# A change to a kernel

A Trainium2 kernel in raw Bass. Each change is traced through the code before it is run; then its result is given, and at the end why.

## The inputs

From the reference program:

~~~python
D_MODEL = 1024
BATCH = 1
SEQ = 256
DEPTH = 1
GRID_W = 64
CTX_LEN = 256
HEAD_DIM = 64
ROPE_THETA = 10000.0
NORM_EPS = 1e-6
Q_BLOCK = 128
DIFF_HEADS = 4
DIFF_V_DIM = 2 * HEAD_DIM
DIFF_WIDTH = DIFF_HEADS * DIFF_V_DIM
GQA_Q_HEADS = 8
GQA_KV_HEADS = 2
GQA_GROUP = GQA_Q_HEADS // GQA_KV_HEADS
GQA_WIDTH = GQA_Q_HEADS * HEAD_DIM
MIX_WIDTH = DIFF_WIDTH + GQA_WIDTH
GQA_KV_WIDTH = GQA_KV_HEADS * HEAD_DIM
IN_COLS = 3 * DIFF_WIDTH + GQA_WIDTH + 2 * GQA_KV_WIDTH
_IN_SPLITS = (DIFF_WIDTH, 2 * DIFF_WIDTH, 3 * DIFF_WIDTH,
              3 * DIFF_WIDTH + GQA_WIDTH, 3 * DIFF_WIDTH + GQA_WIDTH + GQA_KV_WIDTH)
PEER_HEADS = 8
PEER_N_KEYS = 128
PEER_N_EXPERTS = PEER_N_KEYS * PEER_N_KEYS
PEER_QUERY_DIM = 256
PEER_HALF = PEER_QUERY_DIM // 2
PEER_TOPK = 16
PEER_CHUNK = 128
DEPTH_2 = 2
MIX_WIDTH_2 = D_MODEL
FOURIER_WIDTH = MIX_WIDTH_2 // 2
N_HEADS = (MIX_WIDTH_2 - FOURIER_WIDTH) // HEAD_DIM
N_KV_HEADS = 2
KV_GROUP = N_HEADS // N_KV_HEADS
BLOCK = 128
def setup_inputs(seed=0):
    out = dict(first_inputs(seed))
    for name, value in second_inputs(seed + 1).items():
        if name != "x":
            out[name + "_2"] = value
    return out
def setup_inputs(seed=0):
    import zlib
    import numpy as np
    out = dict(_drawn_inputs(seed))
    spreads = {}
    factors = {'norm1_g': 8.0,
     'norm2_g': 8.0,
     'diff_lq1': 8.0,
     'diff_lq2': 3.224,
     'diff_subln_g': 7.713,
     'gqa_q_norm_g': 8.0,
     'gqa_k_norm_g': 8.0,
     'peer_wq': 3.511,
     'peer_subkeys': 3.488,
     'peer_u': 3.946,
     'peer_v': 3.521,
     'norm1_2': 3.694,
     'b_fourier_2': 3.774,
     'q_norm_2': 8.0,
     'k_norm_2': 8.0,
     'sink_2': 8.0,
     'g_fourier_out_2': 6.167,
     'g_attn_out_2': 5.327,
     'norm2_2': 5.524,
     'conv_b_2': 5.462}
    for name, (base, spread) in spreads.items():
        noise = np.random.default_rng([zlib.crc32(name.encode()), seed]).standard_normal(out[name].shape)
        drawn = base * np.exp(spread * noise) if base else spread * noise
        out[name] = __import__('jax').numpy.asarray(drawn.astype(out[name].dtype))
    for name, factor in factors.items():
        out[name] = (out[name] * factor).astype(out[name].dtype)
    return out
~~~

## The kernel

This version passes the check below. Parts that the changes do not touch are left out, as marked.

~~~python
from contextlib import ExitStack
import numpy as np
import concourse.bass as bass
from concourse import mybir
F32 = mybir.dt.float32
F32R = mybir.dt.float32r
U32 = mybir.dt.uint32
ALU = mybir.AluOpType
ACT = mybir.ActivationFunctionType
AX = mybir.AxisListType
P = 128
D = 1024
S = 256
NC = S // P
KD = D // P
# ... lines 16 to 21 left out
PH = 8
TOPK = 16
NKEY = 128
# ... lines 25 to 29 left out
RING = 4
SLOT = 4096
MOD_A = 4
MOD_B = 6
MOD_C = 2
IN1 = 5
OUT1 = 2
OUT_AT = MOD_A + IN1 + MOD_B
B1_SLOTS = OUT_AT + OUT1 + MOD_C
MODS = MOD_A + MOD_B + MOD_C
# ... lines 40 to 47 left out
assert LSLOTS % RING == 0
# ... lines 49 to 55 left out
def slot_end(j):
    return sum(n for i, n in SPLIT if i <= j)
P_O, P_UP, P_DOWN = slot_end(2), slot_end(6), slot_end(6 + UP)
# ... lines 59 to 66 stand in the diff
LPAR = dict(n1=8, n2=8, qn=64, kn=64, sink=8, gmix=8, bf=512, conv=FT * 8)
def offsets(widths):
    out, at = {}, 0
# ... lines 70 to 83 left out
class Chain:
    def __init__(self, eng, sem, passed):
        self.eng, self.sem, self.passed, self.base, self.n = eng, sem, passed, 0, 0
    def run(self, ins, settle=False):
        ins.then_inc(self.sem, 1)
        self.n += 1
        self.eng.wait_ge(self.sem, self.base + self.n)
        if settle:
            self.eng.sem_inc(self.passed, 1)
    def enter(self, var, per):
        self.start, self.per = self.base + self.n, per
        self.base, self.n = self.start + var * per, 0
# ... lines 96 to 102 stand in the diff
        def sem(name):
            return stack.enter_context(nc.semaphore(name))
        ring = sb("ring", [P, RING, SLOT])
        with nc.sbuf_tensor("arena", [P, 82 * 256], F32) as arena, nc.sbuf_tensor("hT", [P, KD, S], F32) as hT, \
                nc.sbuf_tensor("skb", [P, 2 * PH * NKEY], F32) as skb, nc.sbuf_tensor("wqb", [P, KD, 256], F32) as wqb:
            pass
        arena_r = sb("arena_r", [P, 82 * 256], F32R)
        hH = sb("hH", [P, KD, S], F32R)
        skb_r = sb("skb_r", [P, 2 * PH * NKEY], F32R)
        wqb_r = sb("wqb_r", [P, KD * 256], F32R)
        sil4 = sb("sil4", [P, KD, 4], F32R)
        xr = sb("xr", [P, NC, D])
        cst = sb("cst", [P, CW])
        lps = sb("lps", [P, LAYERS, LW])
# ... lines 117 to 124 stand in the diff
        ps = stack.enter_context(nc.psum_tensor("ps", [P, 8, 512], F32))
        def area(kb, *shape, of=arena):
            n = int(np.prod(shape))
            a = of[:, kb * 256:kb * 256 + n]
            if len(shape) == 2:
                return a.rearrange("p (a b) -> p a b", a=shape[0])
            if len(shape) == 3:
                return a.rearrange("p (a b c) -> p a b c", a=shape[0], b=shape[1])
            return a
# ... lines 134 to 139 left out
        ident = con("ident")
# ... lines 141 to 170 left out
        oL = area(0, KD, S, of=arena_r)
        wHo = [area(kb, PIECE, of=arena_r) for kb in (8, 22, 32)]
        wLo = [area(kb, PIECE, of=arena_r) for kb in (12, 26, 36)]
# ... lines 174 to 188 stand in the diff
        kraw2 = area(16, NC, 128)
        qrow2 = area(17, NC, 512)
        krow2 = area(21, NC, 128)
# ... lines 192 to 213 left out
        junk = area(28, D)
# ... lines 215 to 219 left out
        ss = small(32)
# ... lines 221 to 233 left out
        prob = sb("prob", [P, 2, TOPK])
        dots = sb("dots", [P, 2, TOPK])
        gel = sb("gel", [P, 2, TOPK])
        wts = sb("wts", [P, 2, TOPK])
        pz = sb("pz", [P, 2, 4])
# ... lines 239 to 241 left out
        pick = sb("pick", [P, 2, TOPK])
# ... lines 243 to 251 left out
        slot_in = [sem(f"slot_in{i}") for i in range(RING)]
        act_step, dve_step, passed, pool_passed = sem("act_step"), sem("dve_step"), sem("passed"), sem("pool_passed")
        fills = sem("fills")
        silu_exp, silu_ready = sem("silu_exp"), sem("silu_ready")
        mod_used, modrow_out, modcol_done, mod_out, modA_ready = (sem(n) for n in (
            "mod_used", "modrow_out", "modcol_done", "mod_out", "modA_ready"))
# ... lines 258 to 267 left out
        pt_done, pt_act, pt_dve, pv_done, pv_out = (sem(n) for n in ("pt_done", "pt_act", "pt_dve", "pv_done", "pv_out"))
        gd_ready, gb_done, gb_out = sem("gd_ready"), sem("gb_done"), sem("gb_out")
        o_tile, o_hi, o_lo = sem("o_tile"), sem("o_hi"), sem("o_lo")
# ... lines 271 to 281 stand in the diff
        l_rows, lproj_out, l_qk = (sem(n) for n in ("l_rows", "lproj_out", "l_qk"))
        w_hi, w_lo, piece_used = sem("w_hi"), sem("w_lo"), sem("piece_used")
        stile_done, hi_out, lo_out = sem("stile_done"), sem("hi_out"), sem("lo_out")
# ... lines 285 to 291 left out
        block = stack.enter_context(nc.Block())
        def slot(n):
            return ring[:, n % RING, :].rearrange("p (k n) -> p k n", k=KD)
        def lslot(j):
            return ring[:, (B1_SLOTS + j) % RING, :]
        def wait_slot(eng, n):
            eng.wait_ge(slot_in[n % RING], 16 * (n // RING + 1))
        def wait_lslot(eng, l, j):
            n = B1_SLOTS + j
            eng.wait_ge(slot_in[n % RING], l * (16 * LSLOTS // RING) + 16 * (n // RING + 1))
# ... lines 302 to 312 left out
        def leave(eng, ops, g0, parity, off=0):
            for i, parts in enumerate(ops):
# ... lines 315 to 318 left out
                for dst, lo, hi, scale, bias in parts:
                    src = ps[:, g % TB, lo:hi]
                    if parity == 0:
                        if bias is not None:
                            last = nc.scalar.activation(dst, src, ACT.Identity, bias=bias, scale=scale)
                        elif scale is not None:
                            last = nc.scalar.activation(dst, src, ACT.Copy, scale=scale)
                        else:
                            last = nc.scalar.activation(dst, src, ACT.Copy)
                    elif bias is not None:
                        last = nc.vector.tensor_scalar(dst, src, scale, bias, ALU.mult, ALU.add)
                    elif scale is not None:
                        last = nc.vector.tensor_scalar(dst, src, scale, None, ALU.mult)
                    else:
                        last = nc.vector.tensor_copy(dst, src)
                last.then_inc(tile_act if parity == 0 else tile_dve, 1)
# ... lines 335 to 341 stand in the diff
            for p in pieces:
                if p >= 4 * MOD_B:
                    continue
                if p % 4 == 0:
                    wait_slot(act, MOD_A + IN1 + p // 4)
                if p >= PIECES:
                    act.wait_ge(m_used, p - PIECES + 1)
                nc.scalar.activation(wHm[p % PIECES], mod_raw(p), ACT.Copy).then_inc(m_hi, 1)
        def mod_rest(dve, *pieces):
            for p in pieces:
                if p >= 4 * MOD_B:
# ... lines 353 to 356 left out
        def row_tiles(rows, n=NC):
            return [[rows[:, j, k * P:(k + 1) * P] for j in range(n)] for k in range(KD)]
# ... lines 359 to 364 left out
        def in_high(act, *pieces):
            for p in pieces:
                b, q = IN_AT[p]
                if q == 0:
                    wait_slot(act, MOD_A + b)
                if p >= PIECES:
                    act.wait_ge(in_used, p - PIECES + 1)
                nc.scalar.activation(wH1[p % PIECES], in_raw(p), ACT.Copy).then_inc(in_hi, 1)
# ... lines 373 to 382 left out
        def out_high(act, *pieces):
            for p in pieces:
# ... lines 385 to 388 left out
                nc.scalar.activation(wHo[p % PIECES], out_raw(p), ACT.Copy).then_inc(wo_hi, 1)
        def out_rest(dve, *pieces):
            for p in pieces:
                dve.wait_ge(wo_hi, p + 1)
                nc.vector.tensor_tensor(wLo[p % PIECES], out_raw(p), wHo[p % PIECES].bitcast(F32), ALU.subtract)\
                    .then_inc(wo_lo, 1)
# ... lines 395 to 404 left out
        def weight_high(act, l, *pieces):
            for p in pieces:
# ... lines 407 to 411 left out
                nc.scalar.activation(wH[p % PIECES], piece_raw(p), ACT.Copy).then_inc(w_hi, 1)
# ... lines 413 to 417 left out
        def tiles_high(act, l, g0, dst, gain):
            for k in range(KD):
                act.wait_ge(stile_done, l * S_TILES + g0 + k + 1)
                nc.scalar.activation(dst[:, k, :], ps[:, k % TB, 0:S], ACT.Copy, scale=gain[:, k:k + 1]).then_inc(hi_out, 1)
# ... lines 422 to 428 left out
        def act_pt(act, m):
# ... lines 430 to 432 left out
            nc.scalar.activation(PT[:, m % 2, 0, :], ps[:, 4, :], ACT.Copy).then_inc(pt_act, 1)
# ... lines 434 to 454 left out
        def _(sp):
            head = CO["lam"][0]
            sp.dma_start(cst[:, 0:head], const[:, 0:head]).then_inc(const_in, 16)
            def b1_used(n):
                if n < MOD_A:
                    sp.wait_ge(mod_used, n + 1)
                elif n < MOD_A + IN1:
                    sp.wait_ge(in_lo, in_end(n - MOD_A))
                elif n < OUT_AT:
                    sp.wait_ge(m_lo, 4 * (n - MOD_A - IN1 + 1))
                else:
                    sp.wait_ge(wo_lo, 4 * (n - OUT_AT + 1))
            def l_used(l, j):
                if j == 3:
                    sp.wait_ge(yt_done, l * 4 + 4)
                elif j == 4:
                    sp.wait_ge(l_yf, l * 2 + 2)
                else:
                    sp.wait_ge(w_lo, l * PL + slot_end(j))
            def load_layer(l, j):
                n = B1_SLOTS + j
                w = 2048 if j in HALF_SLOTS else SLOT
                src = lw[l, j, :, 0:w] if isinstance(l, int) else \
                    lw[bass.ds(l, 1), j, :, 0:w].rearrange("a p n -> (a p) n")
                sp.dma_start(ring[:, n % RING, 0:w], src).then_inc(slot_in[n % RING], 16)
            for n in range(B1_SLOTS):
                if n >= RING:
                    b1_used(n - RING)
                w = 2048 if n == MOD_A + 1 else SLOT
                sp.dma_start(ring[:, n % RING, 0:w], b1w[n, :, 0:w]).then_inc(slot_in[n % RING], 16)
                if n == 1:
                    sp.dma_start(ctxr, ctx.rearrange("(c p) d -> p c d", p=P)).then_inc(ctx_in, 16)
                    sp.dma_start(xr[:, :, :], x.rearrange("(c p) d -> p c d", p=P)).then_inc(x_in, 16)
                if n == 3:
                    sp.dma_start(cst[:, head:CW], const[:, head:CW]).then_inc(const2_in, 16)
            sp.dma_start(lps[:, :, :], lpar.rearrange("l p n -> p l n")).then_inc(lpar_in, 16)
            sp.wait_ge(modcol_done, MOD_A + MOD_B)
            sp.dma_start(wqb[:, :, :], wq[0, :, :].rearrange("p (k n) -> p k n", k=KD)).then_inc(wq_in, 16)
            sp.wait_ge(in_used, IP)
            sp.dma_start(skb[:, :], sk).then_inc(sk_in, 16)
            with sp.Fori(1, PH) as h:
# ... lines 496 to 505 stand in the diff
                    l_used(l, j - RING)
                    load_layer(l, j)
                for j in range(RING):
                    l_used(l, LSLOTS - RING + j)
                    load_layer(l + 1, j)
            for j in range(RING, LSLOTS):
                l_used(LAYERS - 1, j - RING)
                load_layer(LAYERS - 1, j)
            sp.wait_ge(l_x, LAYERS + 1)
            sp.dma_start(out.rearrange("(c p) d -> p c d", p=P), xr[:, :, :]).then_inc(out_done, 16)
            sp.wait_ge(out_done, 16)
        @block.gpsimd
# ... lines 518 to 556 stand in the diff
            def mod_rows(i, bank):
                n = i if i < MOD_A else i + IN1 + OUT1
                wait_slot(pe, n)
# ... lines 560 to 562 left out
                last.then_inc(mod_used, 1)
# ... lines 564 to 572 left out
            def mod_cols(i, bank):
                pe.wait_ge(modrow_out, i + 1)
                for jj in range(4):
                    last = nc.tensor.matmul(ps[:, bank, 2 * jj:2 * jj + 2], mod_row(i)[:, jj * P:(jj + 1) * P],
                                            con("sum4")[0:4, :] if mod_split(i) else ident[0:2, 0:2], start=True, stop=True)
                last.then_inc(modcol_done, 1)
# ... lines 579 to 587 left out
            pe.wait_ge(mod_out, MOD_A - 2)
# ... lines 589 to 596 left out
            pe.wait_ge(mod_out, MOD_A)
# ... lines 598 to 703 left out
            for p in range(4 * OUT1):
# ... lines 705 to 707 left out
                pe.wait_ge(wo_lo, p + 1)
# ... lines 709 to 724 left out
            def keys(h):
                pe.wait_ge(wq_in, 16 * h + 16)
                for s in range(2):
                    for k in range(KD):
                        last = nc.tensor.matmul(ps[:, 0, s * S:(s + 1) * S], wqb[:, k, s * P:(s + 1) * P], hT[:, k, :],
# ... lines 730 to 732 left out
                if not (isinstance(h, int) and h == 0):
                    pe.wait_ge(topk_read, 2 * h)
                for c in range(NC):
                    for s in range(2):
                        at = (2 * c + s) * NKEY
                        key = skT[:, 2 * h + s, :] if isinstance(h, int) else \
                            skT[:, bass.ds(2 * h + s, 1), :].rearrange("p a n -> p (a n)")
                        last = nc.tensor.matmul(ps[:, 1, at:at + NKEY], qTs[:, s, c * P:(c + 1) * P], key,
                                                start=True, stop=True)
# ... lines 742 to 754 stand in the diff
                    pe.wait_ge(row_out, t - 1)
                for k in range(4):
                    last = nc.tensor.transpose(ps[:, 2 + t % 2, k * P:(k + 1) * P],
                                               hT[:, 4 * (t % 2) + k, (t // 2) * P:(t // 2 + 1) * P], ident)
# ... lines 759 to 765 left out
            for i in range(MOD_A + MOD_B, MODS):
                mod_rows(i, 2)
                mod_cols(i, 3 - i % 2)
            with pe.Fori(0, PH - 2) as i:
                experts(i * 2, 0)
                experts(i * 2 + 1, 1)
                keys(i + 2)
            experts(STAGES - 4, 0)
            experts(STAGES - 3, 1)
            pe.wait_ge(gd_ready, 2)
            for k in range(8):
                last = nc.tensor.matmul(ps[:, 2 + k // 4, (k % 4) * P:(k % 4 + 1) * P], ones, diag2[:, k, :],
                                        start=True, stop=True)
            last.then_inc(gb_done, 1)
            experts(STAGES - 2, 0, close=True)
            experts(STAGES - 1, 1, close=True)
            pe.wait_ge(gb_out, 2)
            with pe.Fori(0, LAYERS) as l:
                off = l * (L_TILES // 2)
                def drained(g):
                    pe.wait_ge(tile_act, off + (T_BASE + g) // 2)
# ... lines 787 to 791 left out
                def split_tiles(g0, rows, halves=1):
                    for k in range(KD):
# ... lines 794 to 796 left out
                        for c in range(NC):
                            last = nc.tensor.matmul(ps[:, k % TB, c * P:(c + 1) * P], rows[:, c, k * P:(k + 1) * P],
                                                    scale_diag[:, halves * c + k * halves // KD, :], start=True, stop=True)
                        last.then_inc(stile_done, 1)
                def products(p, triples):
                    pe.wait_ge(w_lo, l * PL + p + 1)
                    for dst, ah, al, cols_, first, end in triples:
                        nc.tensor.matmul(dst, ah, wH[p % PIECES][:, cols_], start=first, stop=False, skip_group_check=True)
                        nc.tensor.matmul(dst, ah, wL[p % PIECES][:, cols_], start=False, stop=False, skip_group_check=True)
                        last = nc.tensor.matmul(dst, al, wH[p % PIECES][:, cols_], start=False, stop=end,
                                                skip_group_check=True)
                    last.then_inc(piece_used, 1)
# ... lines 809 to 918 left out
                for k in range(FT):
                    pe.wait_ge(act_ready, l * FT + k + 1)
                    products(P_DOWN + k, [
                        (ps[:, 4 + 2 * n + c, :], actH[:, k, c * P:(c + 1) * P], actL[:, k, c * P:(c + 1) * P],
                         slice(n * 512, (n + 1) * 512), k == 0, k == FT - 1) for c in range(NC) for n in range(2)])
                pe.wait_ge(dn_out, 4 * l + 4)
        @block.scalar
        def _(act):
            chain = Chain(act, act_step, passed)
            act.wait_ge(const_in, 16)
            nc.scalar.activation(silu, con("c2").rearrange("p (k v) -> p k v", v=2), ACT.Exp, scale=-1.0)\
# ... lines 930 to 938 stand in the diff
                nc.scalar.activation(root[:, 0:n], inv[:, 0:n], ACT.Sqrt).then_inc(root_done, 1)
            def mod_row_out(i, bank):
                if mod_split(i):
# ... lines 942 to 948 stand in the diff
            squares(ctxr, ss, 0)
            act.wait_ge(x_in, 16)
            squares(xr, ss, 2)
            act.sem_inc(sq_done, 1)
            roots(4, 1)
            for i in range(MOD_A):
# ... lines 955 to 957 left out
            for k in range(KD):
                act.wait_ge(n1_done, k + 1)
                for v in range(2):
                    half = slice((1 - v) * S, (2 - v) * S)
                    last = nc.scalar.activation(hH1[:, k, half], ps[:, k % TB, half], ACT.Identity,
                                                bias=modc[:, k, v:v + 1], scale=scA[:, k, v:v + 1])
                last.then_inc(n1_hi, 1)
            in_high(act, 1, 2, 3, 4, 5, 6)
            def rows_out(b, j):
                src = ps[:, IN_BANK[b] + j, :]
                if b == 0:
                    nc.scalar.activation(krow[:, j, 0:512], src, ACT.Copy).then_inc(proj_act, 1)
                elif b == 1:
                    nc.scalar.activation(gkraw[:, j, :], src[:, 0:128], ACT.Copy)
                    nc.scalar.activation(vrow[:, j, 512:640], src[:, 128:256], ACT.Copy).then_inc(proj_act, 1)
                elif b == 2:
                    nc.scalar.activation(gqraw[:, j - 2, :], src, ACT.Copy).then_inc(proj_act, 1)
                else:
                    nc.scalar.activation(vrow[:, j, 0:512], src, ACT.Copy).then_inc(proj_act, 1)
# ... lines 977 to 988 left out
            nc.scalar.activation(sqq, gqraw, ACT.Square).then_inc(sq_done, 1)
# ... lines 990 to 1002 left out
            for m, (c, t) in enumerate(units()):
# ... lines 1004 to 1006 left out
                for s in range(2):
                    nc.scalar.activation(E[:, m % 2, s, :], ps[:, 2 * (m % 2) + s, :], ACT.Exp,
                                         bias=nmx[:, m % 2, s:s + 1], scale=HD ** -0.5,
                                         accum_out=zs[:, m % 2, s:s + 1]).then_inc(exp_done, 1)
# ... lines 1011 to 1018 left out
            nc.scalar.activation(E[:, 0, :, :], orow[:, :, 0:512], ACT.Square).then_inc(sq_done, 1)
# ... lines 1020 to 1022 left out
            for k in range(KD):
                act.wait_ge(o_tile, k + 1)
                src = ps[:, k % TB, 0:S]
                if k < DIFF:
                    ins = nc.scalar.activation(oH[:, k, :], src, ACT.Copy, scale=con("subg"))
                else:
                    ins = nc.scalar.activation(oH[:, k, :], src, ACT.Copy)
                ins.then_inc(o_hi, 1)
            out_high(act, *range(2, 4 * OUT1))
            act.wait_ge(wo_out, 3)
            squares(xr, ss, 0, 1)
            act.sem_inc(sq_done, 1)
            roots(2, 4)
            leave(act, ops_norm2(), T_NORM2, 0)
            def query_out(h):
                act.wait_ge(q_done, h + 1)
                if not (isinstance(h, int) and h == 0):
                    act.wait_ge(s_done, h)
                nc.scalar.activation(qTs[:, :, :], ps[:, 0, :].rearrange("p (s n) -> p s n", s=2), ACT.Copy)\
                    .then_inc(q_out, 1)
            def softmax(n, c):
# ... lines 1044 to 1058 stand in the diff
                nc.scalar.activation(hrow[:, t // 2, (t % 2) * 512:(t % 2) * 512 + 512], ps[:, 2 + t % 2, :], ACT.Copy)\
                    .then_inc(row_out, 1)
            query_out(1)
            mod_row_out(MOD_A + MOD_B, 2)
# ... lines 1063 to 1089 stand in the diff
                off = l * (L_TILES // 2)
                chain.enter(l, 9)
                table(ACT.Sqrt)
                act.wait_ge(l_x, l + 1)
                squares(xr, ss, 0, 1)
                act.sem_inc(sq_done, 1)
# ... lines 1096 to 1100 left out
                for b in range(3):
# ... lines 1102 to 1104 left out
                    for c in range(NC):
                        src = ps[:, 4 + (2 * b + c) % 4, :]
                        if b == 0:
                            nc.scalar.activation(qraw2[:, c, :], src, ACT.Copy).then_inc(lproj_out, 1)
                        elif b == 1:
                            nc.scalar.activation(kraw2[:, c, :], src[:, 0:128], ACT.Copy)
                            nc.scalar.activation(vrow2[:, c, :], src[:, 128:256], ACT.Copy).then_inc(lproj_out, 1)
                        else:
                            nc.scalar.activation(urow[:, c, :], src, ACT.Copy).then_inc(lproj_out, 1)
                    if b == 1:
                        act.wait_ge(lproj_out, l * 6 + 4)
                        nc.scalar.activation(sqk2, kraw2, ACT.Square)
                        nc.scalar.activation(sqq2, qraw2, ACT.Square).then_inc(sq_done, 1)
# ... lines 1118 to 1120 left out
                def mix_square(c, half):
                    return nc.scalar.activation(junk_l, mixr[:, c, half * 512:(half + 1) * 512], ACT.Square,
                                                accum_out=ss[:, 2 * c + half:2 * c + half + 1])
                leave(act, ops_at(), T_BASE + L_AT, 0, off)
                leave(act, ops_lqk(), T_BASE + L_QK, 0, off)
                for m in range(8):
# ... lines 1127 to 1135 left out
                    if m < 4:
                        act.wait_ge(yt_done, l * 4 + m + 1)
                        nc.scalar.activation(yT[:, m, :], ps[:, 5, 0:S], ACT.Copy).then_inc(yt_out, 1)
# ... lines 1139 to 1143 left out
                    nc.scalar.activation(PT2[:, m % 2, :], ps[:, 6 + m % 2, :], ACT.Copy).then_inc(l_pto, 1)
# ... lines 1145 to 1159 left out
                act.sem_inc(sq_done, 1)
# ... lines 1161 to 1170 left out
                def act_high(ft):
                    act.wait_ge(act_prod, l * FT + ft + 1)
                    nc.scalar.activation(actH[:, ft, :], sig[:, ft % 2, :], ACT.Copy).then_inc(act_hi, 1)
# ... lines 1174 to 1193 left out
        def _(dve):
# ... lines 1195 to 1197 left out
            def variance(n, width):
                run(V.tensor_scalar(mean[:, 0:n], ss[:, 0:n], 1.0 / width, EPS, ALU.mult, ALU.add))
                V.reciprocal(inv[:, 0:n], mean[:, 0:n]).then_inc(var_ready, 1)
            def newton(n, call):
# ... lines 1202 to 1204 left out
                run(V.tensor_scalar(tmp[:, 0:n], tmp[:, 0:n], -0.5, 1.5, ALU.mult, ALU.add))
                run(V.tensor_tensor(rstd[:, 0:n], root[:, 0:n], tmp[:, 0:n], ALU.mult))
            def rotate(dst, src, cos, sin, nh, parts, t):
# ... lines 1208 to 1219 left out
                else:
                    s3 = src.rearrange("p (h s d) -> p h s d", s=2, d=half)
                    d3 = t[1][:, 0:w].rearrange("p (h s d) -> p h s d", s=2, d=half)
                    n3 = sin.rearrange("p (s d) -> p s d", s=2)
                    for s in range(2):
# ... lines 1225 to 1232 stand in the diff
            run(V.reciprocal(silu, silu))
            V.tensor_tensor(sil2, silu, con("c2").rearrange("p (k v) -> p k v", v=2), ALU.mult).then_inc(silu_ready, 1)
            dve.wait_ge(silu_ready, 1)
# ... lines 1236 to 1239 left out
            variance(4, D)
            newton(4, 1)
            for j in range(4):
                src = ctxr[:, j, :] if j < 2 else xr[:, j - 2, :]
# ... lines 1244 to 1246 left out
            def mod_bias(i, bank):
                dve.wait_ge(modcol_done, i + 1)
                V.tensor_tensor(modc[:, 4 * i:4 * i + 4, :], ps[:, bank, 0:8].rearrange("p (j v) -> p j v", v=2),
                                bm[:, 4 * i:4 * i + 4, :], ALU.add).then_inc(mod_out, 1)
            for i in range(MOD_A):
                mod_bias(i, 6 + i % 2)
            dve.wait_ge(mod_out, MOD_A)
            run(V.tensor_scalar(scA, modc[:, 8:16, :], 1.0, None, ALU.add))
# ... lines 1255 to 1270 left out
            V.reduce_sum(lam[:, 2:4], hot[:, 0:128].rearrange("p (a b) -> p a b", a=2), axis=AX.X).then_inc(lam_sum, 1)
# ... lines 1272 to 1290 left out
            dve.sem_inc(qk_ready, 1)
# ... lines 1292 to 1301 left out
            def attn_probs(m):
# ... lines 1303 to 1315 left out
                else:
                    dve.sem_inc(probs_ready, 1)
# ... lines 1318 to 1350 left out
            dve.wait_ge(mod_out, MOD_A + MOD_B)
# ... lines 1352 to 1369 left out
            for k in range(KD):
                dve.wait_ge(o_hi, k + 1)
                src, high = ps[:, k % TB, 0:S], oH[:, k, :].bitcast(F32)
                if k < DIFF:
                    ins = V.scalar_tensor_tensor(oL[:, k, :], src, con("subg"), high, ALU.mult, ALU.subtract)
                else:
                    ins = V.tensor_tensor(oL[:, k, :], src, high, ALU.subtract)
                ins.then_inc(o_lo, 1)
# ... lines 1378 to 1382 left out
            def gated(row, banks, call0):
                for i, (c, n, bank) in enumerate(banks):
# ... lines 1385 to 1387 left out
                    V.tensor_tensor(dst, dst, t, ALU.add).then_inc(wo_out, 1)
# ... lines 1389 to 1408 left out
            def topk(n, h, c):
                dve.wait_ge(s_done, h + 1)
                dve.sem_inc(passed, 1)
                for s in range(2):
                    top16(sval[:, s, :], sidx[:, s, :], ps[:, 1, (2 * c + s) * NKEY:(2 * c + s + 1) * NKEY])
                dve.sem_inc(topk_read, 1)
                c3 = cand.rearrange("p (a b) -> p a b", a=TOPK)
                run(V.tensor_tensor(c3, sval[:, 0, :].unsqueeze(2).broadcast_to([P, TOPK, TOPK]),
                                    sval[:, 1, :].unsqueeze(1).broadcast_to([P, TOPK, TOPK]), ALU.add), settle=True)
                top16(best[:, c, :], pos[:, 0, :], cand)
                V.tensor_scalar(pz[:, c, 0:1], best[:, c, 0:1], -1.0, None, ALU.mult).then_inc(best_ready, 1)
# ... lines 1420 to 1423 left out
                h3 = hot.rearrange("p (k a) -> p k a", a=TOPK)
                h4 = hot.rearrange("p (s k a) -> p s k a", s=2, a=TOPK)
                run(V.tensor_tensor(h3, posf[:, :, :].rearrange("p s k -> p (s k)").unsqueeze(2).broadcast_to([P, 32, TOPK]),
# ... lines 1427 to 1480 stand in the diff
            variance(2, D)
            newton(2, 5)
            for c in range(NC):
                run(V.scalar_tensor_tensor(xr[:, c, :], xr[:, c, :], rstd[:, c:c + 1], con("fg"), ALU.mult, ALU.mult))
# ... lines 1485 to 1488 left out
            dve.sem_inc(l_x, 1)
            with dve.Fori(0, LAYERS) as l:
                off = l * (L_TILES // 2)
                chain.enter(l, LAYER_STEPS)
                def normed(call):
                    square_of_chunk1()
                    if call == 6:
                        V.tensor_copy(lp[:, :], lps[:, bass.ds(l, 1), :].rearrange("p a n -> p (a n)")).then_inc(l_par, 1)
                    dve.wait_ge(sq_done, l * 4 + call)
                    variance(2, D)
                    newton(2, l * 4 + call)
                    for c in range(NC):
                        last = V.tensor_scalar(scale_diag[:, c, :], ident, rstd[:, c:c + 1], None, ALU.mult)
# ... lines 1502 to 1525 left out
                def lrows(m):
# ... lines 1527 to 1532 left out
                    if m in (4, 6):
                        n = m // 2 - 2
                        dve.wait_ge(l_yf, 2 * l + n + 1)
                        V.tensor_tensor(mixr[:, n, 0:512], ps[:, 5, :], lpv("bf"), ALU.add).then_inc(l_yfo, 1)
# ... lines 1537 to 1573 left out
                for i in range(4):
# ... lines 1575 to 1577 left out
                    V.tensor_tensor(dst, dst, ps[:, 4 + i, :], ALU.add).then_inc(l_oo, 1)
# ... lines 1579 to 1592 left out
                for ft in range(FT):
                    for t in range(2):
# ... lines 1595 to 1599 left out
                        V.scalar_tensor_tensor(cx[:, 0:S - 1], hx[:, 1:S], cv[:, ft, 4 * t + 2:4 * t + 3], cx[:, 0:S - 1],
                                               ALU.mult, ALU.add).then_inc(up_conv, 1)
# ... lines 1602 to 1612 left out
                for i in range(4):
                    dst = xr[:, i % 2, (i // 2) * 512:(i // 2 + 1) * 512]
                    V.tensor_tensor(dst, dst, ps[:, 4 + i, :], ALU.add).then_inc(dn_out, 1)
                dve.wait_ge(dn_out, 4 * l + 4)
                dve.sem_inc(l_x, 1)
# ... lines 1618 to 1634 left out
def kernel(**inp):
# ... lines 1636 to 1642 left out
    def rows(vec):
# ... lines 1644 to 1661 left out
    const = dict(
        ident=np.eye(P, dtype=np.float32),
# ... lines 1664 to 1672 left out
    const = np.ascontiguousarray(np.concatenate([const[n] for n in CONST], axis=1))
# ... lines 1674 to 1678 left out
    b1w = np.stack([slot_of(m) for m in mods[:MOD_A] + [ktiles(parts[n]) for n in ("dk", "kv", "gq", "dv", "dq")]
                    + mods[MOD_A:MOD_A + MOD_B] + [ktiles(wout[:, i * 512:(i + 1) * 512]) for i in range(OUT1)]
                    + mods[MOD_A + MOD_B:]])
    wq = np.stack([ktiles(a["peer_wq"][0][:, h * 256:(h + 1) * 256]) for h in range(PH)])
    sk = np.ascontiguousarray(a["peer_subkeys"][0].reshape(2 * PH, NKEY, P).transpose(2, 0, 1).reshape(P, -1))
    lw, lpar = [], []
    for l in range(LAYERS):
        w2 = a["w_in_2"][l]
        wo = a["w_o_2"][l]
        wo = np.concatenate([wo[0:FW], swap_heads(wo[FW:], 0)], axis=0)
        up, down = a["w_up_2"][l], a["w_down_2"][l]
        s = [ktiles(swap_heads(w2[:, FW:FW + 512], 1)), ktiles(w2[:, FW + 512:]), ktiles(w2[:, 0:FW])]
        s.append(np.concatenate([ktiles(cd), ktiles(-sd)], axis=1))
        s.append(ktiles(a["w_fourier_2"][l]))
        s += [ktiles(wo[:, i * 512:(i + 1) * 512]) for i in range(2)]
        for j in range(UP):
            s.append(np.concatenate([ktiles(up[:, at:at + P]) for i in range(2) for at in
                                     (j * 256 + i * P, FF + j * 256 + i * P)], axis=1))
        s += [ktiles(down[j * 512:(j + 1) * 512]) for j in range(DOWN)]
        lw.append(np.stack([slot_of(m) for m in s]))
        cw, cb = a["conv_w_2"][l], a["conv_b_2"][l]
        taps = np.concatenate([cw, cb[None]], axis=0).reshape(4, 2, FT, P).transpose(3, 2, 1, 0).reshape(P, -1)
        lpar.append(np.concatenate([
            cols(a["norm1_2"][l]), cols(a["norm2_2"][l]), rows(a["q_norm_2"][l]), rows(a["k_norm_2"][l]),
            rows(swap_heads(a["sink_2"][l], 0)),
# ... lines 1704 to 1710 stand in the diff
    out = nc.dram_tensor("out_x", (S, D), F32, kind="ExternalOutput").ap()
    program(nc, *args, out)
    r = run_bass_kernel_spmd(nc, [arrays], core_ids=[0])
    return r.results[0]["out_x"].reshape(1, S, D)
~~~

## The check

Each version is built for the chip and then run in the instruction-level simulator with its race detector on. The run must end, and the outputs must be finite and agree with the reference within bounds. A version can fail by a data race, a semaphore race, a deadlock, NaN or inf, wrong values, a read of memory that it has not written, or a refusal by the build. The simulator fills memory that was never written with NaN and refuses most reads of bytes that still belong to an earlier tile.

## Change 1, to the kernel above

~~~diff
--- before.py
+++ after.py
@@ -59,8 +59,8 @@
 assert PL % PIECES == 0
 S_NORM1, S_MIX, S_NORM2 = 0, 8, 16
 S_TILES = 24
-UR = 8
-VR = 8
+NS = 16
+GROUP = 4
 STAGES = NC * PH
 CONST = dict(ident=128, c2=16, bmod=48, n1g=8, n2g=8, subg=1, lam=256, gqn=64, gkn=64,
              cos1=128, sin1=128, cos2=128, sin2=128, iota=16, mask=512, dfts=1024, fg=1024, sum4=2)
@@ -96,7 +96,7 @@
     def leave(self, trips):
         assert self.n == self.per, f"{self.n} steps, {self.per} declared"
         self.base, self.n = self.start + trips * self.per, 0
-def program(nc, x, ctx, const, lpar, b1w, wq, sk, u, v, lw, out):
+def program(nc, x, ctx, const, lpar, b1w, wq, sk, uv, lw, out):
     with ExitStack() as stack:
         def sb(name, shape, dt=F32):
             return stack.enter_context(nc.sbuf_tensor(name, shape, dt))
@@ -117,8 +117,7 @@
         lp = sb("lp", [P, LW])
         modrow = wqb[:, 0:4, :].rearrange("p a b -> p (a b)").rearrange("p (a b) -> p a b", a=2)
         sm = sb("sm", [P, 512])
-        ids_u = sb("ids_u", [P, 2, TOPK], U32)
-        ids_v = sb("ids_v", [P, 2, TOPK], U32)
+        ids = sb("ids", [P, 2, TOPK], U32)
         pos = sb("pos", [P, 2, TOPK], U32)
         sidx = sb("sidx", [P, 2, TOPK], U32)
         wk = sb("wk", [P, 2 * P])
@@ -174,15 +173,17 @@
         g1b = area(68, D)
         diag1 = area(72, 8, P)
         xn2 = area(0, NC, D)
-        row_ring = [ring[:, (B1_SLOTS + i) % RING, j * D:(j + 1) * D] for i in range(RING) for j in range(SLOT // D)]
-        urows, vrows = row_ring[0:UR], row_ring[UR:UR + VR]
-        diag = area(58, 4, P)
-        qTs = area(60, 2, S)
+        pairs_at = [ring[:, (B1_SLOTS + i) % RING, j * 2 * D:(j + 1) * 2 * D] for i in range(RING) for j in range(2)] \
+            + [area(8 * i, 2 * D) for i in range(NS - 2 * RING)]
+        urows, vrows = [a[:, 0:D] for a in pairs_at], [a[:, D:2 * D] for a in pairs_at]
         hrow = area(64, NC, D)
-        modrow_c = area(0, 2, 512)
+        diag = area(72, 4, P)
+        qTs = area(74, 2, S)
+        modrow_c = area(80, 512)
         skT = skb[:, :].rearrange("p (h n) -> p h n", n=NKEY)
-        g2b = area(0, D)
-        diag2 = area(4, 8, P)
+        g2b = wqb[:, 0:4, :].rearrange("p a b -> p (a b)")
+        diag2 = wqb[:, 4:8, :].rearrange("p a b -> p (a b)").rearrange("p (a b) -> p a b", a=8)
+        junk_h = hrow[:, 0, :]
         scale_diag = area(16, 4, P)
         urow = area(8, NC, FW)
         qraw2 = area(12, NC, 512)
@@ -271,11 +272,10 @@
         wo_hi, wo_lo, wo_used, wo_out = sem("wo_hi"), sem("wo_lo"), sem("wo_used"), sem("wo_out")
         row_done, row_out = sem("row_done"), sem("row_out")
         q_done, q_out, s_done, topk_read = sem("q_done"), sem("q_out"), sem("s_done"), sem("topk_read")
-        idu_ready, idv_ready = sem("idu_ready"), sem("idv_ready")
+        ids_ready = sem("ids_ready")
         best_ready, prob_done = sem("best_ready"), sem("prob_done")
-        u_in = [sem(f"u_in{i}") for i in range(UR)]
-        v_in = [sem(f"v_in{i}") for i in range(VR)]
-        u_free, v_free = sem("u_free"), sem("v_free")
+        pair_in = [sem(f"pair_in{i}") for i in range(NS)]
+        pair_free = sem("pair_free")
         dots_ready, gelu_done, w_ready = sem("dots_ready"), sem("gelu_done"), sem("w_ready")
         diag_ready = sem("diag_ready")
         x_final = sem("x_final")
@@ -335,7 +335,9 @@
         def mod_split(i):
             return MOD_A <= i < MOD_A + MOD_B
         def mod_row(i):
-            return (modrow if i < MOD_A + MOD_B else modrow_c)[0:4 if mod_split(i) else 2, i % 2, :]
+            if i >= MOD_A + MOD_B:
+                return modrow_c[0:2, :]
+            return modrow[0:4 if mod_split(i) else 2, i % 2, :]
         def mod_raw(p):
             return ring[:, (MOD_A + IN1 + p // 4) % RING, (p % 4) * PIECE:(p % 4 + 1) * PIECE]
         def mod_high(act, *pieces):
@@ -496,10 +498,8 @@
                 sp.wait_ge(q_done, h)
                 sp.dma_start(wqb[:, :, :], wq[bass.ds(h, 1), :, :].rearrange("a p (k n) -> (a p) k n", k=KD))\
                     .then_inc(wq_in, 16)
-            sp.wait_ge(v_free, 16 * STAGES + VR - 8)
             for j in range(RING):
-                if j == 2:
-                    sp.wait_ge(v_free, 16 * STAGES + VR)
+                sp.wait_ge(pair_free, NS + TOPK * (STAGES - 1) + 2 * j + 2)
                 load_layer(0, j)
             with sp.Fori(0, LAYERS - 1) as l:
                 for j in range(RING, LSLOTS):
@@ -518,39 +518,29 @@
         def _(pool):
             nc.gpsimd.memset(zero, 0.0).then_inc(fills, 1)
             nc.gpsimd.memset(ones, 1.0).then_inc(fills, 1)
-            def gather_u(n, c, k):
-                pool.wait_ge(u_free, 16 * n + k + 1)
+            def gather(n, c, k):
+                pool.wait_ge(pair_free, TOPK * n + k + 1)
                 pool.sem_inc(pool_passed, 1)
-                pool.indirect_dma_start(urows[k % UR], None, u,
-                                        bass.IndirectOffsetOnAxis(ap=ids_u[:, c, k:k + 1], axis=0))\
-                    .then_inc(u_in[k % UR], 16)
-            def gather_v(n, c, k):
-                pool.wait_ge(v_free, 16 * n + k + 1)
+                pool.indirect_dma_start(pairs_at[k], None, uv,
+                                        bass.IndirectOffsetOnAxis(ap=ids[:, c, k:k + 1], axis=0))\
+                    .then_inc(pair_in[k], 16)
+            def stage(n, c):
+                pool.wait_ge(ids_ready, n + 1)
                 pool.sem_inc(pool_passed, 1)
-                pool.indirect_dma_start(vrows[k % VR], None, v,
-                                        bass.IndirectOffsetOnAxis(ap=ids_v[:, c, k:k + 1], axis=0))\
-                    .then_inc(v_in[k % VR], 16)
-            def stage(n, c, with_u=True, with_v=True):
-                if with_u:
-                    pool.wait_ge(idu_ready, n + 1)
+                for k in range(TOPK):
+                    gather(n, c, k)
+            pool.wait_ge(wo_lo, 4 * OUT1)
+            pool.wait_ge(ids_ready, 1)
+            pool.sem_inc(pool_passed, 1)
+            for k in range(TOPK):
+                if k == 4:
+                    pool.wait_ge(mod_used, MOD_A + MOD_C)
                     pool.sem_inc(pool_passed, 1)
-                for k in range(TOPK):
-                    if with_u:
-                        gather_u(n, c, k)
-                    if with_v:
-                        if k == 0:
-                            pool.wait_ge(idv_ready, n)
-                            pool.sem_inc(pool_passed, 1)
-                        gather_v(n - 1, 1 - c, k)
-            pool.wait_ge(wo_lo, 4 * OUT1)
-            stage(0, 0, with_v=False)
-            pool.wait_ge(mod_used, MOD_A + MOD_C)
-            pool.sem_inc(pool_passed, 1)
-            with pool.Fori(0, PH - 1) as i:
+                gather(0, 0, k)
+            stage(1, 1)
+            with pool.Fori(1, PH) as i:
+                stage(i * 2, 0)
                 stage(i * 2 + 1, 1)
-                stage(i * 2 + 2, 0)
-            stage(STAGES - 1, 1)
-            stage(STAGES, 0, with_u=False)
         @block.tensor
         def _(pe):
             pe.wait_ge(const_in, 16)
@@ -742,13 +732,12 @@
                 last.then_inc(s_done, 1)
             def experts(n, c, close=False):
                 for k in range(TOPK):
-                    pe.wait_ge(diag_ready, 16 * n + k + 1)
-                    pe.wait_ge(v_in[k % VR], 32 * n + 16 * (k // VR) + 16)
+                    pe.wait_ge(diag_ready, TOPK * n + k + 1)
                     for b in range(2):
                         last = nc.tensor.matmul(ps[:, 4 + 2 * c + b, :], diag[:, k % 4, :],
-                                                vrows[k % VR][:, b * 512:(b + 1) * 512], start=False,
+                                                vrows[k][:, b * 512:(b + 1) * 512], start=False,
                                                 stop=(close and k == TOPK - 1), skip_group_check=True)
-                    last.then_inc(v_free, 1)
+                    last.then_inc(pair_free, 1)
             keys(0)
             for t in range(4):
                 if t >= 2:
@@ -930,9 +919,9 @@
                 .then_inc(silu_exp, 1)
             def table(func):
                 chain.run(nc.scalar.activation(unused, con("ident")[:, 0:1], func))
-            def squares(rows, acc, j0, n=NC):
+            def squares(rows, acc, j0, n=NC, waste=junk):
                 for j in range(n):
-                    ins = nc.scalar.activation(junk, rows[:, j, :], ACT.Square, accum_out=acc[:, j0 + j:j0 + j + 1])
+                    ins = nc.scalar.activation(waste, rows[:, j, :], ACT.Square, accum_out=acc[:, j0 + j:j0 + j + 1])
                     chain.run(ins)
             def roots(n, call):
                 act.wait_ge(var_ready, call)
@@ -942,7 +931,9 @@
                     act.wait_ge(m_used, 4 * (i - MOD_A + 1))
                 else:
                     act.wait_ge(mod_used, i + 1 if i < MOD_A else i + 1 - MOD_B)
-                if i >= 2:
+                if i >= MOD_A + MOD_B:
+                    act.wait_ge(modcol_done, i)
+                elif i >= 2:
                     act.wait_ge(modcol_done, i - 1)
                 nc.scalar.activation(mod_row(i), ps[0:4 if mod_split(i) else 2, bank, :], ACT.Copy).then_inc(modrow_out, 1)
             act.wait_ge(ctx_in, 16)
@@ -1044,15 +1035,16 @@
                 act.wait_ge(best_ready, n + 1)
                 nc.scalar.activation(prob[:, c, :], best[:, c, :], ACT.Exp, bias=pz[:, c, 0:1],
                                      accum_out=pz[:, c, 1:2]).then_inc(prob_done, 1)
-            def gelu(n, c):
-                act.wait_ge(dots_ready, n + 1)
-                nc.scalar.activation(gel[:, c, :], dots[:, c, :], ACT.Gelu).then_inc(gelu_done, 1)
-            def diagonals(n, c):
-                act.wait_ge(w_ready, n + 1)
-                for k in range(TOPK):
-                    act.wait_ge(v_free, 16 * n + k - 3 + VR)
-                    nc.scalar.activation(diag[:, k % 4, :], ident, ACT.Copy, scale=wts[:, c, k:k + 1])\
-                        .then_inc(diag_ready, 1)
+            def experts(n, c):
+                for g in range(TOPK // GROUP):
+                    act.wait_ge(dots_ready, TOPK * n + GROUP * (g + 1))
+                    part = slice(GROUP * g, GROUP * (g + 1))
+                    nc.scalar.activation(gel[:, c, part], dots[:, c, part], ACT.Gelu).then_inc(gelu_done, 1)
+                    act.wait_ge(w_ready, (TOPK // GROUP) * n + g + 1)
+                    for k in range(GROUP * g, GROUP * (g + 1)):
+                        act.wait_ge(pair_free, TOPK * n + k - 3 + NS)
+                        nc.scalar.activation(diag[:, k % 4, :], ident, ACT.Copy, scale=wts[:, c, k:k + 1])\
+                            .then_inc(diag_ready, 1)
             query_out(0)
             for t in range(4):
                 act.wait_ge(row_done, t + 1)
@@ -1063,27 +1055,21 @@
             softmax(0, 0)
             mod_row_out(MOD_A + MOD_B + 1, 2)
             softmax(1, 1)
-            gelu(0, 0)
+            experts(0, 0)
             with act.Fori(0, PH - 2) as i:
                 softmax(i * 2 + 2, 0)
-                diagonals(i * 2, 0)
-                gelu(i * 2 + 1, 1)
+                experts(i * 2 + 1, 1)
+                query_out(i + 2)
                 softmax(i * 2 + 3, 1)
-                diagonals(i * 2 + 1, 1)
-                query_out(i + 2)
-                gelu(i * 2 + 2, 0)
+                experts(i * 2 + 2, 0)
             softmax(STAGES - 2, 0)
-            diagonals(STAGES - 4, 0)
-            gelu(STAGES - 3, 1)
+            experts(STAGES - 3, 1)
             softmax(STAGES - 1, 1)
-            diagonals(STAGES - 3, 1)
-            gelu(STAGES - 2, 0)
-            diagonals(STAGES - 2, 0)
-            gelu(STAGES - 1, 1)
-            diagonals(STAGES - 1, 1)
+            experts(STAGES - 2, 0)
+            experts(STAGES - 1, 1)
             table(ACT.Sqrt)
             act.wait_ge(wo_out, 6)
-            squares(xr, ss, 0, 1)
+            squares(xr, ss, 0, 1, waste=junk_h)
             act.sem_inc(sq_done, 1)
             roots(2, 5)
             with act.Fori(0, LAYERS) as l:
@@ -1225,8 +1211,7 @@
                         run(V.tensor_tensor(d3[:, :, s, :], s3[:, :, 1 - s, :],
                                             n3[:, s, :].unsqueeze(1).broadcast_to([P, nh, half]), ALU.mult))
                 return V.tensor_tensor(dst, t[0][:, 0:w], t[1][:, 0:w], ALU.add)
-            dve.sem_inc(u_free, UR)
-            dve.sem_inc(v_free, VR)
+            dve.sem_inc(pair_free, NS)
             dve.wait_ge(silu_exp, 1)
             dve.wait_ge(const_in, 16)
             run(V.tensor_scalar(silu, silu, 1.0, None, ALU.add))
@@ -1427,54 +1412,49 @@
                                     con("iota").unsqueeze(1).broadcast_to([P, 32, TOPK]), ALU.is_equal))
                 run(V.tensor_tensor(h4, h4, sif[:, :, :].unsqueeze(2).broadcast_to([P, 2, TOPK, TOPK]), ALU.mult))
                 run(V.tensor_reduce(pick[:, :, :].rearrange("p s k -> p (s k)"), h3, AX.X, ALU.add))
-                V.scalar_tensor_tensor(ids_u[:, c, :], pick[:, 0, :], float(NKEY), pick[:, 1, :], ALU.mult, ALU.add)\
-                    .then_inc(idu_ready, 1)
+                V.scalar_tensor_tensor(ids[:, c, :], pick[:, 0, :], float(NKEY), pick[:, 1, :], ALU.mult, ALU.add)\
+                    .then_inc(ids_ready, 1)
+            def weights(n, c, g):
+                part = slice(GROUP * g, GROUP * (g + 1))
+                dve.wait_ge(gelu_done, (TOPK // GROUP) * n + g + 1)
+                V.scalar_tensor_tensor(wts[:, c, part], prob[:, c, part], pz[:, c, 2:3], gel[:, c, part],
+                                       ALU.mult, ALU.mult).then_inc(w_ready, 1)
             def products(n, c):
-                for k in range(TOPK):
-                    dve.wait_ge(u_in[k % UR], 32 * n + 16 * (k // UR) + 16)
-                    V.tensor_tensor_reduce(out=urows[k % UR], in0=urows[k % UR], in1=hrow[:, c, :],
-                                           scale=1.0, scalar=0.0, op0=ALU.mult, op1=ALU.add,
-                                           accum_out=dots[:, c, k:k + 1]).then_inc(u_free, 1)
-                    if k == 12:
-                        dve.wait_ge(idu_ready, n + 1)
-                        if not (isinstance(n, int) and n < 2):
-                            dve.wait_ge(v_free, 16 * (n - 1) + VR)
-                        V.tensor_copy(ids_v[:, c, :], ids_u[:, c, :]).then_inc(idv_ready, 1)
-                dve.wait_ge(u_free, 16 * n + 16 + UR)
-                dve.sem_inc(dots_ready, 1)
-            def weights(n, c):
-                dve.wait_ge(prob_done, n + 1)
-                run(V.reciprocal(pz[:, c, 2:3], pz[:, c, 1:2]))
-                dve.wait_ge(gelu_done, n + 1)
-                V.scalar_tensor_tensor(wts[:, c, :], prob[:, c, :], pz[:, c, 2:3], gel[:, c, :], ALU.mult, ALU.mult)\
-                    .then_inc(w_ready, 1)
+                for g in range(TOPK // GROUP):
+                    for k in range(GROUP * g, GROUP * (g + 1)):
+                        dve.wait_ge(pair_in[k], 16 * n + 16)
+                        V.tensor_tensor_reduce(out=urows[k], in0=urows[k], in1=hrow[:, c, :],
+                                               scale=1.0, scalar=0.0, op0=ALU.mult, op1=ALU.add,
+                                               accum_out=dots[:, c, k:k + 1]).then_inc(dots_ready, 1)
+                    if g == 0:
+                        dve.wait_ge(prob_done, n + 1)
+                        run(V.reciprocal(pz[:, c, 2:3], pz[:, c, 1:2]))
+                    else:
+                        weights(n, c, g - 1)
+                weights(n, c, TOPK // GROUP - 1)
             topk(0, 0, 0)
             topk(1, 0, 1)
             dve.wait_ge(row_out, 4)
-            products(0, 0)
-            weights(0, 0)
             for i in range(MOD_A + MOD_B, MODS):
                 mod_bias(i, 3 - i % 2)
+            products(0, 0)
             with dve.Fori(0, PH - 1) as i:
                 chain.enter(i, 2 * (4 * 3 + 1 + 7 + 1))
                 topk(i * 2 + 2, i + 1, 0)
                 products(i * 2 + 1, 1)
-                weights(i * 2 + 1, 1)
                 topk(i * 2 + 3, i + 1, 1)
                 products(i * 2 + 2, 0)
-                weights(i * 2 + 2, 0)
                 chain.leave(PH - 1)
             dve.wait_ge(mod_out, MODS)
             for k in range(8):
                 last = V.tensor_scalar(diag2[:, k, :], ident, modc[:, 40 + k, 0:1], None, ALU.mult)
             last.then_inc(gd_ready, 1)
             products(STAGES - 1, 1)
-            weights(STAGES - 1, 1)
             dve.wait_ge(gb_done, 2)
             V.tensor_copy(g2b.rearrange("p (b n) -> p b n", b=2), ps[:, 2:4, :]).then_inc(gb_out, 1)
             dve.wait_ge(gb_out, 2)
             for c in range(NC):
-                dve.wait_ge(v_free, 16 * (STAGES - 1 + c) + VR)
+                dve.wait_ge(pair_free, NS + TOPK * (STAGES - 1 + c))
                 gated(g2b, [(c, n, 4 + 2 * c + n) for n in range(2)], 4 + 2 * c)
             square_of_chunk1()
             dve.wait_ge(sq_done, 5)
@@ -1704,7 +1684,7 @@
             cols(np.concatenate([a["g_fourier_out_2"][l], swap_heads(a["g_attn_out_2"][l], 0)])),
             rows(a["b_fourier_2"][l]), taps], axis=1))
     arrays = dict(x=a["x"][0], ctx=a["ctx"][0], const=const, lpar=np.stack(lpar), b1w=b1w, wq=wq, sk=sk,
-                  u=a["peer_u"][0], v=a["peer_v"][0], lw=np.stack(lw))
+                  uv=np.concatenate([a["peer_u"][0], a["peer_v"][0]], axis=1), lw=np.stack(lw))
     nc = bacc.Bacc("TRN2", target_bir_lowering=False, num_devices=1)
     arrays = {f"in_{n}": np.ascontiguousarray(w) for n, w in arrays.items()}
     args = [nc.dram_tensor(n, w.shape, mybir.dt.from_np(w.dtype), kind="ExternalInput").ap() for n, w in arrays.items()]
~~~

### Trace

**Step 1. The diff in order.**
- Constants: `UR`/`VR` go; `NS = 16` and `GROUP = 4` come.
- `program` takes one `uv` tensor instead of `u` and `v`; the host concatenates on axis 1, giving rows of 2048.
- `ids_u`, `ids_v` become `ids`.
- `pairs_at`: eight pairs in the ring, eight in arena KiB 0 to 64. `diag` moves to 72, `qTs` to 74, `modrow_c` to 80 (single buffer), `g2b` and `diag2` into `wqb`; `junk_h` is `hrow` chunk 0.
- Semaphores: `ids_ready`, `pair_in[16]`, `pair_free` replace six names.
- SP: new waits before the layer 0 loads. Pool: `gather` and `stage` rewritten.
- PE: `experts` drops the `v_in` wait and increments `pair_free`.
- ACT: `squares` gets `waste`; `mod_row_out` waits differently; `gelu` and `diagonals` merge into `experts` in groups of four.
- DVE: `products` and `weights` interleave by group; `mod_bias` for the last two moves before `products(0, 0)`.

**Step 2. Memory of the pairs.** `B1_SLOTS` = 4+5+6+2+2 = 19. Pairs 0 to 3 lie in ring slots 3 and 0, pairs 4 to 7 in slots 1 and 2. The last modulation loads are n=15 (slot 3), 16 (0), 17 (1), 18 (2). Could the first gather overwrite weights? Slots 3 and 0 hold the output weights, released by `pool.wait_ge(wo_lo, 4 * OUT1)`. Slots 1 and 2 are released by `mod_used` 6 at `if k == 4`. `xn2` and the output pieces, in arena 0 to 64, are consumed before any top-k, and `ids_ready` 1 follows that. `hrow` is 64 to 72, `diag` 72 to 74, `qTs` 74 to 76, `modrow_c` 80 to 82: disjoint. Whether `hot` or `cand` stand in the arena is in left-out lines.

**Step 3. `modrow_c` with one buffer.** For i=10 the wait is `modcol_done` 10; for i=11 it is 11, which is `mod_cols(10)` complete. The rewrite of row 11 therefore follows the read of row 10. The earlier `mod_bias` needs only ACT's `query_out(1)`, `softmax(0, 0)` and the two rows, none of which needs `products(0)`: it makes progress.

**Step 4. `g2b` and `diag2` in `wqb`.** `wqb[:, 4:8]` holds 4·256 = 1024 = 8·128 values. DVE writes it after `topk(15)`, which waited `s_done` 8, hence after `keys(7)` read the last `wqb` weights. No overlap in time.

**Step 5. PE without the DMA wait.** Does anything order the gather before `vrows[k]` is read? DVE waits `pair_in[k]` at 16n+16, increments `dots_ready`; ACT waits 16n+4(g+1), does the Gelu; DVE increments `w_ready`; ACT waits it and writes `diag`; PE waits `diag_ready`. One semaphore counts the whole row, so the second half has landed too. Ordered through the chain. `ids` chunk c is rewritten in `topk(n)` after `products(n-2)` waited on all sixteen gathers.

**Step 6. Counts of `pair_free`.** DVE gives 16, PE one per expert. Gather (n, k) needs 16n+k+1, the release of pair k in stage n-1. The diagonal k needs 16n+k-3+16, the matmul of k-4. SP's j=3 needs 16+240+8, the release of pair 7 in stage 15. The DVE chain declares 2·(12+1+7+1); the reciprocal moved from `weights` into `products` keeps one step per stage.

**Step 7. Progress, first and middle trips.** New dependency: ACT's `experts(n)` now cannot issue the Gelu of group 2 until it has written diagonals 4 to 7 of the same stage, and those need PE to have run experts 0 to 3 of that stage. DVE in turn cannot finish `products(n)` without the Gelus of all four groups. So `products(n)` on DVE now depends on PE being inside `experts(n)`. Stage 0: PE has passed `keys(1)` and the modulation rows, then enters `experts(0)`: fine. Middle, i=2: PE runs `experts(4)`, `experts(5)`, `keys(4)`. `keys(4)` stands between stages 5 and 6 and needs ACT's `query_out(4)`, which follows ACT's `experts(5)`, and `topk_read` 8, from DVE's `topk(7)`, which follows `products(5)`. None needs stage 6. It flows.

**Step 8. Progress, the tail.** PE after its loop (stages 0 to 11) runs:
`experts(STAGES - 4, 0)`, `experts(STAGES - 3, 1)`, `pe.wait_ge(gd_ready, 2)`, the eight `diag2` matmuls, then `experts(STAGES - 2, 0, close=True)`. So PE does not enter stage 14 before `gd_ready` 2.

Who makes `gd_ready` 2? DVE, by `last.then_inc(gd_ready, 1)` on `diag2`, placed after `with dve.Fori(0, PH - 1)`. The last trip, i=6, ends with `products(14, 0)`. DVE must therefore complete `products(14)` first.

Run stage 14 by hand. After stage 13 `pair_free` is 16+16·14 = 240.
- DVE group 0: dots to 228, then the reciprocal. ACT: Gelu group 0, `gelu_done` 57, waits `w_ready` 57.
- DVE group 1: dots to 232, `weights(0)` gives `w_ready` 57. ACT writes diagonals 0 to 3; k=3 needs 224+0+16 = 240, met. ACT: Gelu group 1, `gelu_done` 58, waits `w_ready` 58.
- DVE group 2: dots to 236, `weights(1)` gives 58. ACT's diagonal k=4 needs 224+1+16 = 241. Only PE's first matmul pair of stage 14 brings 241, and PE sits at `gd_ready` 2. ACT stops.
- DVE group 3: dots to 240, then `weights(2)` waits `gelu_done` 59. ACT would issue that Gelu only after diagonals 4 to 7. DVE stops.

PE waits for DVE, DVE for ACT, ACT for PE.

**Step 9. Can something else break the ring?** Could `gd_ready` reach 2 earlier? The other increment belongs to the first gate (`diag1`); its line is left out, but the wait for 2 paired with `gb_done` 2 fits one increment per gate. Does any other engine add to `pair_free`? Only DVE's initial `NS` and PE's `experts`. In the removed code `gelu(14)` came before any stage 14 diagonal, so the removed `weights(14)` on DVE needed nothing from PE's stage 14; the merge creates the dependency. It depends on no timing.

**Step 10. Forecast.** The cycle at stage 14 between `gd_ready`, `gelu_done` and `pair_free` is certain on every schedule. Memory and ordering closed in the printed lines; arena placement of unseen scratch is only a possibility. The run is expected to hang before the output.

Verdict before the run: it deadlocks (chance of passing: 4 in 100).

### Result

The version deadlocked.

~~~text
DeadlockException: Deadlock detected!
simulate(): machine quiescent with 46 timeline(s) still parked — deadlock:
  core 0 I-109: parked on SemWait { wait: SyncWait { sync_type: semaphore, id: 189, ant_name: Some("pair_free"), wait_mode: sem_ge_imm, wait_value: Some(258), wait_reg: None }, receive_overhead_ns: 0 }
  core 0 I-2252: parked on SemWait { wait: SyncWait { sync_type: semaphore, id: 154, ant_name: Some("gd_ready"), wait_mode: sem_ge_imm, wait_value: Some(2), wait_reg: None }, receive_overhead_ns: 29 }
  core 0 I-519: parked on SemWait { wait: SyncWait { sync_type: semaphore, id: 189, ant_name: Some("pair_free"), wait_mode: sem_ge_reg, wait_value: None, wait_reg: Some("Pool_tmp_516") }, receive_overhead_ns: 8 }
[cut]
~~~

## Trying a fix

Step 8 found it. I-2252 is PE's `gd_ready` 2; I-109's `pair_free` 258 is SP's 16+240+2 at j=0, a bystander like Pool's register wait. `experts(14)` must precede PE's `gd_ready` wait; the wait must still precede `experts(15)`, since `diag2` precedes `products(15)`.

~~~diff
--- before.py
+++ after.py
@@ -762,4 +762,5 @@
             experts(STAGES - 4, 0)
             experts(STAGES - 3, 1)
+            experts(STAGES - 2, 0, close=True)
             pe.wait_ge(gd_ready, 2)
             for k in range(8):
@@ -767,5 +768,4 @@
                                         start=True, stop=True)
             last.then_inc(gb_done, 1)
-            experts(STAGES - 2, 0, close=True)
             experts(STAGES - 1, 1, close=True)
             pe.wait_ge(gb_out, 2)
~~~

Stage 14 now raises `pair_free` to 256 with no gate wait, so `products(14)` ends, `diag2` gives `gd_ready` 2, and PE continues into stage 15. No count changes, and the gate matmuls still use banks 2 and 3, apart from the expert sums in banks 4 to 7. The remaining risk is a fault the hang hid: unseen scratch such as `hot` or `cand` overlapping the arena pairs, or a user of `wqb` or KiB 80. Chance of passing: 84 in 100.

The patched version passed the check.

The run confirms that moving stage 14 of `experts` ahead of the `gd_ready` wait cures the cycle; it was not run on a chip. No part of the change is given up. "The wait must still precede `experts(15)`" is false: `products(15)` does not wait for `gb_done`, so the gate matmuls could also follow `experts(15)`. The feared overlaps of unseen scratch did not show.

## Why change 1 failed

The rule comes from the code: a set of waits can never be met when each wait's increment sits behind another of the waits. Before the change PE had the same order, but `gelu(n, c)` covered the whole stage before any diagonal, so `weights(14)` needed nothing from PE's stage 14. A chip would hang too (not run); the Trainium skill's page on debugging hangs lists unsatisfiable semaphore waits as a cause.

The trace in hindsight. The forecast was right, and by the real cause. Step 8 decided it: its counts recount correctly, and the reported `gd_ready` wait is the one it named. Step 9 correctly explains why the removed `gelu` order was free of the cycle. Step 6's formulas agree with SP's reported value at j=0.

One sentence of step 2 is false: it calls n=15 to 18 the last modulation loads. `OUT_AT` is 15 and `OUT1` is 2, so n=15 and 16 are the output weights, as the step itself then says of slots 3 and 0, and only n=17 and 18 are modulation. The forecast does not rest on it.

Step 2 left the place of `hot` and `cand` to unseen lines, and step 9 inferred the first `gd_ready` increment from the paired wait. The reported wait fits that inference. The patched version, which differs only in PE order, settles the arena doubt for the simulator only.

To carry over. When work that was done once per stage is split into groups interleaved between engines, list what each group now needs from the consumer of the same stage. Then check the tail, where that consumer may stand at a wait fed only after the producer's whole stage.
